# A change to a kernel

A Trainium2 kernel in Tile. Each change is traced through the code before it is run; then its result is given, and at the end why.

## The inputs

From the reference program:

~~~python
D_MODEL = 1024
BATCH = 1
SEQ = 1024
DEPTH = 1
CTX_LEN = 256
GRID_W = 64
D_CONV = 1024
CONV_W = 3
N_HEADS = 8
DK = 64
DV = 128
D_MLSTM = N_HEADS * DV
D_FF = 4 * D_MODEL
CHUNK = 128
N_DIR = 2
N_BRANCH = 2
EPS = 1e-6
STATE_SPLITS = (N_HEADS * DK, D_MLSTM, N_DIR * N_HEADS, N_DIR * N_HEADS)
REST_SPLITS = (N_HEADS * DK, D_MLSTM, D_CONV, D_CONV, D_CONV, N_BRANCH * D_MODEL)
COL_SPLITS = STATE_SPLITS + REST_SPLITS
D_IN = sum(COL_SPLITS)
N_STATE_COLS = sum(STATE_SPLITS)
COL_OFFSETS = tuple(np.cumsum(COL_SPLITS)[:-1].tolist())
STATE_OFFSETS = tuple(np.cumsum(STATE_SPLITS)[:-1].tolist())
F_GATE_OFFSET = N_HEADS * DK + D_MLSTM + N_DIR * N_HEADS
kernel_name = "hybrid_conv_mlstm_prefix_dit"
_drawn_inputs = setup_inputs
def setup_inputs(seed: int = 0) -> dict:
    key = jax.random.key(seed)
    ks = jax.random.split(key, 20)
    def nrm(k, shape, s):
        return jax.random.normal(k, shape, jnp.float32) * s
    b_in = nrm(ks[7], (DEPTH, D_IN), 0.02)
    b_in = b_in.at[:, F_GATE_OFFSET:F_GATE_OFFSET + N_DIR * N_HEADS].add(
        jnp.tile(jnp.linspace(3.0, 6.0, N_HEADS), N_DIR))
    return {
        "x": nrm(ks[0], (BATCH, SEQ, D_MODEL), 1.0),
        "c": nrm(ks[1], (BATCH, D_MODEL), 1.0),
        "ctx": nrm(ks[2], (BATCH, CTX_LEN, D_MODEL), 1.0),
        "c_ctx": nrm(ks[3], (D_MODEL,), 1.0),
        "w_mod": nrm(ks[4], (DEPTH, D_MODEL, 6 * D_MODEL), 0.5 * D_MODEL ** -0.5),
        "b_mod": nrm(ks[5], (DEPTH, 6 * D_MODEL), 0.02),
        "norm1_w": 1.0 + nrm(ks[6], (DEPTH, D_MODEL), 0.02),
        "w_in": nrm(ks[8], (DEPTH, D_MODEL, D_IN), D_MODEL ** -0.5),
        "b_in": b_in,
        "conv_w": nrm(ks[9], (DEPTH, CONV_W, D_CONV), 0.5),
        "mlstm_norm_w": 1.0 + nrm(ks[10], (DEPTH, D_MLSTM), 0.02),
        "w_conv_out": nrm(ks[11], (DEPTH, D_CONV, D_MODEL), D_CONV ** -0.5),
        "w_mlstm_out": nrm(ks[12], (DEPTH, D_MLSTM, D_MODEL), D_MLSTM ** -0.5),
        "w_out": nrm(ks[13], (DEPTH, D_MODEL, D_MODEL), D_MODEL ** -0.5),
        "norm2_w": 1.0 + nrm(ks[14], (DEPTH, D_MODEL), 0.02),
        "w_ff1": nrm(ks[15], (DEPTH, D_MODEL, D_FF), D_MODEL ** -0.5),
        "w_ff2": nrm(ks[16], (DEPTH, D_FF, D_MODEL), D_FF ** -0.5),
        "final_norm_w": 1.0 + nrm(ks[17], (D_MODEL,), 0.02),
    }
def setup_inputs(seed=0):
    import zlib
    import numpy as np
    out = dict(_drawn_inputs(seed))
    spreads = {}
    factors = {'ctx': 24.792,
     'c_ctx': 27.344,
     'norm1_w': 6.798,
     'mlstm_norm_w': 64.0,
     'norm2_w': 48.784,
     'final_norm_w': 8.045,
     'w_mlstm_out': 3.082}
    for name, (base, spread) in spreads.items():
        noise = np.random.default_rng([zlib.crc32(name.encode()), seed]).standard_normal(out[name].shape)
        drawn = base * np.exp(spread * noise) if base else spread * noise
        out[name] = __import__('jax').numpy.asarray(drawn.astype(out[name].dtype))
    for name, factor in factors.items():
        out[name] = (out[name] * factor).astype(out[name].dtype)
    return out
~~~

## The kernel

This version passes the check below. Parts that the changes do not touch are left out, as marked.

~~~python
from contextlib import ExitStack
import concourse.bass as bass
import concourse.tile as tile
from concourse import mybir
from concourse._compat import with_exitstack
F32 = mybir.dt.float32
F32R = mybir.dt.float32r
AF = mybir.ActivationFunctionType
ALU = mybir.AluOpType
PSUM = bass.MemoryType.PSUM
P = 128
D = 1024
KT = 8
T = 1024
TT = 8
NCTX = 2
H = 8
NF = 32
EPS = 1e-6
NPG = 36
NPG2 = 5
PAD_C, PAD_W, PAD_R = 96, 72, 54
PUMP = 1300.0
ORDER = (
    "m3 x2 x1 x3 h3 x0 h2 h0 n2 h1 m2 m0 r1 n3 m1 n0 r0 y1 k0 n1 m7 f0 y0 f1 m4 c0 c1 f2 m5 u0 m6 r2 r3 y2 m8 j0 c2 u1 m9 "
    "w0 f4 r4 f5 y3 w1 l0 u2 m11 y4 z0 m10 j1 m13 z1 f6 f3 c3 m12 g0 c4 u3 m14 u4 r5 v0 y5 g1 m15 j4 j3 c5 j2 r6 x4 g2 x6 "
    "y6 c6 u5 r7 j5 h4 b0 x7 u6 f7 y7 h7 j6 g3 x8 x5 c7 u7 v1 n7 v2 g4 g5 j7 g6 h6 g7 n4 h5 b1 h8 b2 n6 n5 x9 t1 e0 f15 f11 "
    "f12 h9 u12 n9 t2 u15 f10 u11 s2 f16 u10 f13 t0 s1 f14 s0 j11 t3 j10 n8 u13 u14 f20 f21 f17 j15 s3 j12 u16 u17 j17 u21 "
    "j16 g10 j14 u20 g11 g12 j13 f22 f24 t5 f27 f26 g13 j20 g14 u22 f23 u27 C0 s5 g15 f25 t4 g16 g17 s4 j22 t7 t6 e1 u23 "
# ... lines 30 to 35 stand in the diff
YC = 448
U_K, U_Q, U_O, U_X, U_GC, U_GB, U_MA, U_MB = 0, 4, 8, 16, 24, 32, 40, 48
NUNIT = 56
COLS = {}
_off = 0
for _name, _n in (("unit_b", NUNIT), ("n1", 8), ("n2", 8), ("mn", 8), ("cw", 24), ("bmod", 48), ("c2", 16)):
    COLS[_name] = (_off, _n)
    _off += _n
NCOL = _off
CST = {}
_off = 0
for _name, _n in (("ident", 128), ("mask", 256), ("ones", 128), ("ident2", 128), ("flip", 128), ("dsel", 128), ("t2", 64), ("tri", 256), ("e", 8), ("sel", 16), ("selt", 128), ("selc", 16), ("selct", 32), ("ec", 2), ("comb", 2)):
    if _name == "ident2":
        NCST0 = _off
    CST[_name] = (_off, _n)
    _off += _n
NCST = _off
@with_exitstack
# ... lines 54 to 81 stand in the diff
        return f"{s}_{uid[0]}"
    def page(shape, dt=F32, name="pg"):
        return pg.tile(shape, dt, tag="pg", name=nm(name))
    def half(name):
        return ws.tile([P, 512], F32, tag="half", name=nm(name), bufs=4)
    cols = cpool.tile([P, NCOL + PAD_C], F32, name="cols")[:, :NCOL]
    cst0 = cpool.tile([P, NCST0], F32, name="cst0")
    cst1 = page([P, NCST - NCST0], name="cst1")
    def col(name, i=0, n=1):
        o = COLS[name][0] + i
        return cols[:, o : o + n]
    def C(name):
        o, n = CST[name]
        if o < NCST0:
            return cst0[:, o : o + n]
        return cst1[:, o - NCST0 : o - NCST0 + n]
    ident, flip = C("ident"), C("flip")
    mask = C("mask").rearrange("p (d t) -> p d t", d=2)
    def split(src, hi, lo, eng_hi=None, eng_lo=None, pin=False):
        p, pinned[0] = pinned[0], pinned[0] or pin
        V.tensor_copy(hi, src) if eng_hi is V else A.activation(hi, src, AF.Copy)
        (eng_lo or G).tensor_tensor(lo, src, hi.bitcast(F32), op=ALU.subtract)
        pinned[0] = p
    def load_w_now(src, eng_lo=None, eng_hi=None):
        n = 1024
        st = ws.tile([P, n], F32, tag="wst", name=nm("wst"))
        dma(st, src, pin=False)
        hi = ws.tile([P, n], F32R, tag="whi", name=nm("whi"))
        lo = ws.tile([P, n], F32R, tag="wlo", name=nm("wlo"))
        split(st, hi, lo, eng_hi, eng_lo)
        return hi, lo
    stream, ready = [], []
    def fetch(n=1):
        while stream and len(ready) < n:
            ready.append(load_w_now(*stream.pop(0)))
    def take():
        fetch(1)
        w = ready.pop(0)
# ... lines 120 to 124 left out
    def pump_one():
        if beside:
            for f in beside.pop(0):
                keep(f)()
        while pumps:
# ... lines 130 to 132 left out
            except StopIteration:
                pumps.pop(0)
# ... lines 135 to 139 left out
    def keep(f):
        def call(*a, **kw):
            p, pinned[0] = pinned[0], True
            f(*a, **kw)
            pinned[0] = p
        return call
# ... lines 146 to 150 left out
    wm = ps_es.enter_context(tc.tile_pool(name="wm", bufs=2))
# ... lines 152 to 167 left out
    G.memset(sil32, 0.0)
# ... lines 169 to 173 left out
    def wide(st, eng_hi=None, eng_lo=None):
        hi, lo = page([P, 1024], F32R, "whi"), page([P, 1024], F32R, "wlo")
        split(st, hi, lo, eng_hi, eng_lo, pin=True)
        return hi, lo
    def load_wide(src, **kw):
        st = page([P, 1024], name="wst")
        dma(st, src)
        return wide(st, **kw)
    def load_wide_s(src, **kw):
        st = ws.tile([P, 1024], F32, tag="wst", name=nm("wst"))
        dma(st, src)
        return wide(st, **kw)
    def rstd_of(xt, scratch):
        ss = ws.tile([P, 1], F32, tag="ss", name=nm("ss"))
        keep(A.activation)(scratch, xt, AF.Square, accum_out=ss)
        sd = ws.tile([P, 1], F32, tag="sd", name=nm("sd"))
        A.activation(sd, ss, AF.Sqrt, bias=eps_c, scale=1.0 / D)
# ... lines 191 to 193 left out
    def transposed(tiles, k):
        b = bank(("m0", "o", "m1", "o")[k % 4])
        for j, t in enumerate(tiles):
            PE.transpose(b[:, j * P : (j + 1) * P], xs[t][:, k * P : (k + 1) * P], ident)
# ... lines 198 to 207 left out
    def mod_rows(k):
        b = bank("o")[:, 0:256]
        for n in (2 * k, 2 * k + 1):
            w = loads.pop(n)
            for j in range(4):
                PE.matmul(b[32 * j : 32 * j + 32, :], sil32[:, 4 * (n % 2) + j, :], w[:, j * 256 : j * 256 + 256], start=n % 2 == 0, stop=n % 2 == 1, skip_group_check=True)
        return b
    def mod_cols(k, r):
        for s_ in range(2):
            PE.matmul(mcol[:, 4 * k + 2 * s_ : 4 * k + 2 * s_ + 2], r[:, s_ * P : (s_ + 1) * P], comb, start=True, stop=True)
        V.tensor_tensor(mod1[:, :, :, k], mcol[:, 4 * k : 4 * k + 4].rearrange("p (s v) -> p v s", s=2), bmod1[:, :, k][:, None, :].to_broadcast([P, 2, 2]), op=ALU.add)
        V.tensor_scalar(mod1[:, :, 1, k], mod1[:, :, 1, k], 1.0, col("n1", k), op0=ALU.add, op1=ALU.mult)
    hh_ = [page([P, T], F32R, "hh") for _ in range(KT)]
    hl_ = [page([P, T], F32R, "hl") for _ in range(KT)]
    def modulate(src, hi, sh, sc, i, keep=None):
        tmp = keep if keep is not None else half("mtmp")[:, : src.free_size()]
        if i % 2 and keep is None:
            A.activation(tmp, src, AF.Identity, bias=sh, scale=sc)
        else:
            V.tensor_scalar(tmp, src, sc, sh, op0=ALU.mult, op1=ALU.add)
# ... lines 228 to 230 left out
    def modulate_split(src, hi, lo, sh, sc, i, keep=None):
        tmp = modulate(src, hi, sh, sc, i, keep)
        if hi is not None:
            (G if i % 2 else V).tensor_tensor(lo, tmp, hi.bitcast(F32), op=ALU.subtract)
# ... lines 235 to 237 left out
    def gemm_unit(w, act, rate=1.0):
        o = [bank(), bank()]
        for hf in range(2):
            for k in range(KT):
                for i, (a, b) in enumerate(PASS):
                    PE.matmul(o[hf], w[a][:, k * P : (k + 1) * P], act[b][k][:, hf * 512 : hf * 512 + 512], start=k == 0 and i == 0, stop=k == KT - 1 and i == 2)
                pump(650 * rate)
        return o
    hT = (hh_, hl_)
    def gemm_k(w, act, hf, o, k):
        for i, (a, b) in enumerate(PASS):
            for w_, o_ in zip(w, o):
                PE.matmul(o_, w_[a][:, k * P : (k + 1) * P], act[b][k][:, hf * 512 : hf * 512 + 512], start=k == 0 and i == 0, stop=k == KT - 1 and i == 2)
# ... lines 251 to 269 left out
    def blocks(name, bufs):
        return *[page([P, 7, 129], name=name) for _ in range(2)], wm.tile([P, 2, 129], F32, tag=name + "7", name=nm(name + "7"), bufs=bufs)
# ... lines 272 to 279 left out
    def v_out(p):
        vb = wm.tile([P, 256], F32, tag="vb", name=nm("vb"), bufs=1)
        if p:
            dma(vb, rows_d[0:1, p * 256 : p * 256 + 256].to_broadcast([P, 256]), pin=False)
        va = blocks("va", 2)
        vc = wm.tile([P, 2, 2, 129], F32, tag="vc", name=nm("vc"), bufs=1)
        for t_ in va:
            G.memset(t_[:, :, 128:129], 1.0)
        G.memset(vc[:, :, :, 128:129], 1.0)
# ... lines 289 to 297 left out
    def begin_v(p):
        wts = []
        fetch(2)
        for _ in range(2):
            hi, lo = [w.rearrange("p (k n) -> p k n", n=256) for w in ready.pop(0)]
# ... lines 303 to 305 left out
    def chunk_v(p, c, vs):
        _, _, _, wts, n = vs
        o = bank()
        for k in range(KT):
# ... lines 310 to 314 left out
            for i, (a, b) in enumerate(((0, 0), (0, 1), (1, 0))):
                PE.matmul(o[:, :n], acts[a], wts[k][b], start=k == 0 and i == 0, stop=k == KT - 1 and i == 2)
# ... lines 317 to 319 left out
    def chunk_out(p, c, vs, o):
        va, vc, vb, _, _ = vs
        for hs_, dst in both(va, c) if c < 8 else [(slice(0, 2), vc[:, :, c - 8])]:
            V.tensor_tensor(dst[:, :, 0:128], o[:, 0:256].rearrange("p (h v) -> p h v", h=2)[:, hs_], vb.rearrange("p (h v) -> p h v", h=2)[:, hs_], op=ALU.add)
# ... lines 324 to 335 left out
    def proj_k(p):
# ... lines 337 to 344 left out
        for k in range(KT):
            for i, (a, b) in enumerate(PASS):
                PE.matmul(o[:, :256], w[a][:, k * P : (k + 1) * P], (hch, hcl)[b][k // 4][:, cs_(k)], start=k == 0 and i == 0, stop=k == KT - 1 and i == 2)
# ... lines 348 to 350 left out
    def proj_q(p):
        q2 = [page([P, 2, 512], name="q2") for _ in range(2)]
# ... lines 353 to 365 left out
    def gates():
# ... lines 367 to 369 left out
        sm = [page([P, 1024], name="sm") for _ in range(3)]
# ... lines 371 to 376 left out
        u, v, r, rc, lf = [small(160) for _ in range(5)]
        A.activation(u, f, AF.Abs)
        A.activation(u, u, AF.Exp, scale=-1.0)
        V.tensor_scalar(v, u, 1.0, None, op0=ALU.add)
        V.tensor_scalar(r, v, -1.0, None, op0=ALU.add)
        V.tensor_tensor(r, u, r, op=ALU.subtract)
        V.reciprocal(rc, v)
        V.tensor_tensor(r, r, rc, op=ALU.mult)
        A.activation(v, v, AF.Ln)
        V.tensor_tensor(r, r, v, op=ALU.add)
        V.scalar_tensor_tensor(lf, f, 0.0, r, op0=ALU.min, op1=ALU.subtract)
        yield
        o = bank("u")
        for d in range(2):
            PE.matmul(o[:, d * 64 : d * 64 + 64], tri[:, d], lf[:, d * 64 : d * 64 + 64], start=True, stop=True)
            b0 = 128 + d * 16
            PE.matmul(o[:, b0 : b0 + 16], tri[:, d], lf[:, b0 : b0 + 16], start=True, stop=False)
            here, there = (8, 0) if d == 0 else (0, 8)
            PE.matmul(o[:, b0 + here : b0 + here + 8], ones, lf[:, b0 + there : b0 + there + 8], start=False, stop=True)
        o2 = bank("m0")
        PE.matmul(o2[:, 0:2], lf[:, 0:128], ones[:, 0:2], start=True, stop=True)
        PE.matmul(o2[0:32, 2:4], lf[:, 128:160], ones[:, 0:2], start=True, stop=True)
# ... lines 399 to 407 left out
        PE.matmul(o[:, 0:256], ga[:, 0:128], IF, start=True, stop=True)
        PE.matmul(o[0:32, 256:384], ga[:, 128:160], ident, start=True, stop=True)
# ... lines 410 to 424 left out
        PE.matmul(o[0:16, 0:16], C("sel"), eb, start=True, stop=True)
        PE.matmul(o[0:16, 16:19], C("selc")[0:32], ec[0:32], start=True, stop=True)
# ... lines 427 to 436 left out
        PE.matmul(o[:, 0:8], C("selt")[0:16], mp[0:16, 0:8], start=True, stop=True)
        PE.matmul(o[:, 8:40], ones[0:16], dg[0:16], start=True, stop=True)
        sel, mpr, ne, dec = small(8), small(1), small(1), small(1)
        V.tensor_tensor(sel, o[:, 0:8], E, op=ALU.mult)
        V.tensor_reduce(mpr, sel, axis=mybir.AxisListType.X, op=ALU.add)
# ... lines 442 to 444 left out
        V.tensor_scalar(dg2, ident, ne, None, op0=ALU.mult)
        A.activation(dec, mpr, AF.Exp, bias=ne)
# ... lines 447 to 451 left out
        PE.transpose(o[:, 128:256], q, ident)
        PE.matmul(o[:, 0:128], ones, dg2, start=True, stop=True)
# ... lines 454 to 463 left out
        PE.matmul(o[:, 0:128], ts, flip, start=True, stop=True)
        PE.matmul(o[:, 128:192], flip, ts[:, 64:128], start=True, stop=True)
        PE.matmul(o[:, 192:256], C("dsel"), td, start=True, stop=True)
        V.tensor_copy(nmr[64:128, 0], o[64:128, 0:128])
        A.activation(nmr[:, 1], nmr[:, 0], AF.Exp, bias=mpr)
        dma(nmd.rearrange("i r t -> r i t"), nmr, pin=False)
# ... lines 470 to 475 left out
    for t_ in wqz:
        G.memset(t_, 0.0)
    def mlstm(p, va, vc, kT, kcT, q2):
        h0 = 2 * p
        cs = blocks("cs", 1)
        def weighted_k(src, wk):
            kt_ = bank("u")
            PE.transpose(kt_[:, 0:128], src, ident)
            kw = wm.tile([P, 2, 2, 64], F32, tag="kw", name=nm("kw"))
            V.tensor_tensor(
                kw, kt_[:, 0:128].rearrange("p (h k) -> p h k", h=2)[:, :, None, :].to_broadcast([P, 2, 2, 64]),
                wk.rearrange("p d h -> p h d")[:, :, :, None].to_broadcast([P, 2, 2, 64]), op=ALU.mult)
            return kw.rearrange("p h d k -> p h (d k)")
        kwc = [weighted_k(kcT[:, c * P : (c + 1) * P], wkc[:, :, c, h0 : h0 + 2]) for c in range(2)]
        kw = weighted_k(kT[:, 0:P], gv["wk"][:, :, 0, h0 : h0 + 2])
        uo = bank("o")
        for hh in range(2):
            for c in range(2):
                PE.matmul(uo[:, hh * 129 : hh * 129 + 129], kwc[c][:, hh], vc[:, hh, c, :], start=c == 0, stop=c == 1)
        uv = uo[:, 0:258].rearrange("p (h v) -> p h v", h=2)
        for c, r_ in ((0, slice(0, 64)), (7, slice(64, 128))):
            for hs_, dst in both(cs, c):
                V.tensor_copy(dst[r_], uv[r_, hs_])
        yield
        us = blocks("us", 1)
        for c in range(8):
            kn = weighted_k(kT[:, (c + 1) * P : (c + 2) * P], gv["wk"][:, :, c + 1, h0 : h0 + 2]) if c < 7 else None
            uo = bank("o")
            for hh in range(2):
                PE.matmul(uo[:, hh * 129 : hh * 129 + 129], kw[:, hh], blk(va, c, hh), start=True, stop=True)
            for hs_, dst in both(us, c):
                A.copy(dst, uo[:, 0:258].rearrange("p (h v) -> p h v", h=2)[:, hs_])
            kw = kn
            yield
        def prep(c):
# ... lines 511 to 514 left out
            dma(e, nmv[0, :, c, h0 : h0 + 2, :].unsqueeze(0).to_broadcast([P, 2, 2, 128]), pin=False)
            w = wm.tile([P, 2, 128], F32, tag="w", name=nm("w"))
            for d in range(2):
                dma(w[d * 64 : d * 64 + 64], nmv[1, d : d + 1, c, h0 : h0 + 2, :].to_broadcast([64, 2, 128]), pin=False)
# ... lines 519 to 523 left out
            for d in range(2):
                ds_ = slice(d * 64, d * 64 + 64)
                G.tensor_tensor(wz[ds_, :, d, :], w[ds_], q2[c // 4][ds_, :, (c % 4) * P : (c % 4) * P + P], op=ALU.mult)
            return e, wz
        def scores(c, e):
            sd = []
            mt = bank(("m0", "m1")[c % 2])
            PE.matmul(mt[:, 0:256], kT[:, c * P : (c + 1) * P], qzz[0][:, c % 2].rearrange("p h t -> p (h t)"), start=True, stop=True)
            for hh in range(2):
                sdt = wm.tile([P, 2, 128], F32, tag="sdt", name=nm("sdt"), bufs=3)
                keep(V.tensor_tensor)(sdt, mt[:, None, hh * P : hh * P + P].to_broadcast([P, 2, 128]), e[:, :, hh], op=ALU.mult)
                sd.append(sdt)
# ... lines 536 to 546 left out
        hs = [page([P, 8, 128], name="hs") for _ in range(2)]
        ssq = wm.tile([P, 2, 8], F32, tag="ssq", name=nm("ssq"), bufs=2)
        for c in range(8):
# ... lines 550 to 552 left out
            for hh in range(2):
                ot = bank("o")
                for d in range(2):
                    os_ = ot[:, d * 129 : d * 129 + 129]
                    PE.matmul(os_, sd[hh][:, d], blk(va, c, hh), start=True, stop=False)
                    PE.matmul(os_, wz[:, hh, d, :], blk(cs, c, hh), start=False, stop=True)
                ots.append(ot)
            if c < 7:
                sd = scores(c + 1, pr[c + 1][0])
            if c < 6:
                pr.append(prep(c + 2))
# ... lines 564 to 576 left out
        A.activation(ssq, ssq, AF.Sqrt, bias=eps_c, scale=1.0 / 128)
        V.reciprocal(ssq, ssq)
        for hh in range(2):
            h = h0 + hh
            hT_ = hs[hh].rearrange("p c v -> p (c v)")
            for c0 in range(0, 8, 4):
                for c in range(c0, c0 + 4):
                    G.tensor_scalar(hs[hh][:, c, :], hs[hh][:, c, :], ssq[:, hh, c : c + 1], None, op0=ALU.mult) if c % 2 else A.activation(hs[hh][:, c, :], hs[hh][:, c, :], AF.Copy, scale=ssq[:, hh, c : c + 1])
                yield
                b = bank("u")
                for c in range(c0, c0 + 4):
                    PE.transpose(b[:, (c - c0) * P : (c - c0 + 1) * P], hs[hh][:, c, :], ident)
# ... lines 589 to 594 left out
    q20 = [page([P, 2, 512], name="q2") for _ in range(2)]
# ... lines 596 to 599 left out
    def feat(g, k):
        v, sl = (0, slice(g * 512, g * 512 + 512)) if g < 2 else (1, cs_(k))
        hi, lo = (hh_[k], hl_[k]) if g < 2 else (hch[k // 4], hcl[k // 4])
# ... lines 603 to 609 left out
        A.activation(xh, xs[t], AF.Square, accum_out=ss)
        sd = ws.tile([P, 1], F32, tag="sd", name=nm("sd"))
        A.activation(sd, ss, AF.Sqrt, bias=eps_c, scale=1.0 / D)
        made["h", t] = xh, sd
    def hat(t):
        xh, sd = made.pop(("h", t))
        rs = ws.tile([P, 1], F32, tag="rs", name=nm("rs"))
        V.reciprocal(rs, sd)
        V.tensor_scalar(xh, xs[t], rs, None, op0=ALU.mult)
        xs[t] = xh
    def item(i):
# ... lines 621 to 624 left out
        elif op in "bz":
            lows.pop((op, n), int)()
        elif op == "r":
            made[op, n] = mod_rows(n)
        elif op == "y":
            r = half("mrow")[:, 0:256]
            V.tensor_copy(r, made.pop(("r", n)))
            made[op, n] = r
        elif op == "c":
            mod_cols(n, made.pop(("y", n)))
# ... lines 635 to 640 left out
        elif op == "f":
            if n == 20:
                for h_ in (hch, hcl):
                    h_ += [page([P, 1024], F32R, "hc") for _ in range(2)]
            made[op, n] = transposed(TILES[g], k)
        elif op == "u":
            hi, _, sh, sc = feat(g, k)
            made[op, n] = modulate(made.pop(("f", n)), hi, sh, sc, k)
        elif op == "j":
            hi, lo, _, _ = feat(g, k)
            (G if k % 2 else V).tensor_tensor(lo, made.pop(("u", n)), hi.bitcast(F32), op=ALU.subtract)
        elif op == "w":
# ... lines 653 to 657 left out
            wkq.append((hi, lo))
# ... lines 659 to 665 left out
        elif op == "v":
            wv0.extend(load_v0(n))
        elif op == "t":
            made[op, n] = chunk_v(0, n, vs0)
        elif op == "s":
            chunk_out(0, n, vs0, made.pop(("t", n)))
# ... lines 672 to 679 left out
    pinned[0] = True
    for i in ORDER.split():
        item(i)
    pinned[0] = False
    pumps.append(gates())
    qzz.append(half("qzz").rearrange("p (i h t) -> p i h t", i=2, h=2))
    G.memset(qzz[0], 0.0)
    kT, kcT = proj_k(0)
    pumps.append(mlstm(0, *vs0[:2], kT, kcT, q20))
    for p in range(1, 4):
# ... lines 690 to 692 left out
        pumps.append(mlstm(p, va, vc, kT, kcT, q2))
    L, R = slice(0, 512), slice(512, 1024)
    homes = {}
    def home(n_, i, n, make, dt=F32, shape=(P, 1024)):
        if (n_, i % n) not in homes:
            homes[n_, i % n] = make(list(shape), dt, n_)
# ... lines 699 to 707 left out
        V.tensor_tensor(o, a, b, op=ALU.subtract)
    def add(o, a, b):
        V.tensor_tensor(o, a, b, op=ALU.add)
    def quads(name, n):
        return [dpool.tile([n, P, w], F32, name=f"{name}{i}") for i, w in enumerate((512, 1024, 1024, 1024))]
    class Pairs:
        FACTOR = {1: ("a", 0, "B11"), 2: ("a", 4, "B21"), 3: ("s34", 4, "B22"), 4: ("d", 0, "T4"), 5: ("s12", 0, "T1"), 6: ("s12", 4, "T2"), 7: ("s34", 0, "T3")}
        def __init__(self, pre, n, rows, ops, early, e11, u4, e22, e12, e21, post):
            self.pre, self.n, self.rows, self.ops, self.early = pre, n, rows, ops, early
            self.e11, self.u4, self.e22, self.e12, self.e21, self.post = e11, u4, e22, e12, e21, post
            self.raw, self.aw, self.us, self.xb, self.wb, self.vb = {}, {}, {}, {}, {}, {}
        def home(self, n_, *a, **kw):
            return home(self.pre + n_, *a, **kw)
        def load_row(self, p, i, own=False):
# ... lines 722 to 725 left out
            dma(st, self.rows(p)[i], pin=pinned[0])
            self.raw.setdefault(p, []).append(st)
# ... lines 728 to 730 left out
        def first_row(self, p):
            hi, lo = [self.home(t_, p, 2, lambda s_, d_, _: in_ws(s_, d_, t_), F32R) if p >= self.early else page([P, 1024], F32R, t_) for t_ in ("whi", "wlo")]
            split(self.raw[p][0], hi, lo, eng_lo=V)
            self.aw[p, "a"] = hi, lo
        def second_block(self, p):
            c = self.raw[p][1]
            t = self.home("a22", p, 2, page, F32R, (P, 2, 512)) if p else page([P, 2, 512], F32R, "a22")
            split(c[:, R], t[:, 0], t[:, 1], eng_lo=V)
            self.aw[p, "d"] = t[:, 0], t[:, 1]
        def sums(self, p):
            a, c = self.raw.pop(p)
# ... lines 742 to 746 left out
        def sums_row(self, p, i):
# ... lines 748 to 752 left out
            split(self.aw[p, "f"][i], hi, lo, eng_lo=V)
# ... lines 754 to 757 left out
        def product(self, p, m, o, more=False):
            n_, k0, b_ = self.FACTOR[m]
            w = self.aw[p, n_]
            for k in range(4):
                for i, (a, b) in enumerate(PASS):
                    keep(PE.matmul)(o, w[a][:, (k0 + k) * P : (k0 + k + 1) * P], self.ops[b_, k][b], start=not more and k == 0 and i == 0, stop=k == 3 and i == 2, skip_group_check=True)
# ... lines 764 to 768 left out
        def m2(self, p):
            self.product(p, 2, self.xb[p], more=True)
            self.e11(p, self.xb.pop(p))
# ... lines 772 to 777 left out
            self.product(p, 7, self.wb[p])
        def m5(self, p):
            z = fbank()
            self.product(p, 5, z)
            u4 = self.u4(p)
            add(u4, z, self.us[p])
            self.e22(p, self.wb[p], u4)
            if p in self.vb:
                self.e12(p, self.vb.pop(p))
        def m3(self, p):
            v = fbank()
            self.product(p, 3, v)
            if p in self.wb:
                self.e12(p, v)
            else:
                self.vb[p] = v
        def m4(self, p):
# ... lines 795 to 802 stand in the diff
                self.m1(p)
                if p == self.early:
                    self.end_d(p - 1)
                self.post(p - 1)
                self.m6(p)
                each(p)
                if n:
                    self.first_row(n)
                    self.second_block(n)
                    if n + 1 < self.n:
                        self.load_pair(n + 1)
                self.m2(p)
                if n:
                    self.sums(n)
                if n is None and last:
                    last()
                self.m7(p)
                each(p)
                self.m5(p)
                if n:
                    self.sums_row(n, 0)
                self.m3(p)
                each(p)
                if n:
                    self.sums_row(n, 1)
                self.m4(p)
# ... lines 829 to 839 left out
    def o_unit(h):
# ... lines 841 to 851 left out
        else:
            right_rows(bq, h - 4, first_rows.pop(h - 4), r, *[page([P, T], name="bsum") for _ in range(2)])
    hops = {}
    for k in range(4):
        hops["B11", k] = hh_[k][:, L], hl_[k][:, L]
        hops["B21", k] = hh_[4 + k][:, L], hl_[4 + k][:, L]
        hops["B22", k] = hh_[4 + k][:, R], hl_[4 + k][:, R]
        hops["T1", k] = hh_[k][:, R], hl_[k][:, R]
    GATES = [(U_MB, 0), (U_O, 2), (U_MB, 1), (U_O, 3), (U_MB, 2), (U_MB, 3)] + [(U_MA, j) for j in range(4)]
    HPAIRS = GATES + [(u, j) for j in range(4) for u in (U_X, U_GC, U_GB)]
    ROWS = "Hx Ha Ha Ha Ha Hx Ha Hx Ha Hx".split()
    sgd = {u: dpool.tile([KT, P, D], F32, name=f"sg{u}") for u in (U_MB, U_MA)}
    hrow, hu4 = {}, {}
    def hb(p, i):
        u, j = HPAIRS[p]
        return col("unit_b", u + j + 4 * i)
    def rows_of(p, i):
        u = HPAIRS[p][0]
        n_ = ROWS[p] if p < len(GATES) else "Hx" if u in (U_X, U_GC) else "Ha"
        return home(n_, i, 2, page)
    def times(dst, o, b):
        V.scalar_tensor_tensor(dst, o, b, dst, op0=ALU.add, op1=ALU.mult)
    def h11(p, o):
        u, c = HPAIRS[p][0], rows_of(p, 0)
# ... lines 876 to 881 left out
    def hu4_(p):
        hu4[p] = half("u4") if HPAIRS[p][0] in (U_GC, U_GB) else rows_of(p, 0)[:, R]
        return hu4[p]
    def h22(p, w, u4):
        u, d = HPAIRS[p][0], rows_of(p, 1)
# ... lines 887 to 894 left out
    def h12(p, v):
        u, j = HPAIRS[p]
        c, u4 = rows_of(p, 0), hu4.pop(p)
# ... lines 898 to 907 left out
    def h21(p, w, u2):
        u, j = HPAIRS[p]
# ... lines 910 to 920 left out
    def hpost(p):
        u, j = HPAIRS[p]
# ... lines 923 to 929 left out
                V.scalar_tensor_tensor(av[:, :, 0:63], xv[:, :, 1:64], col("cw", 16 + n), av[:, :, 0:63], op0=ALU.mult, op1=ALU.add)
        elif u == U_O:
            c, d, f12, f34 = [home(n_, i, 2, page) for n_ in ("Ha", "Hx") for i in range(2)]
            for r, t_ in ((c, f12), (d, f34)):
                V.tensor_tensor(r, r, t_, op=ALU.mult)
            right_rows(bq, j, c, d, f12, f34)
        elif u == U_GB:
            right_rows(aq, j, home("Ha", 0, 2, page), home("Ha", 1, 2, page), home("Hx", 0, 2, page), home("Hx", 1, 2, page))
    HE = 1
    hp = Pairs("H", len(HPAIRS), lambda p: [w_unit[HPAIRS[p][0] + HPAIRS[p][1] + 4 * i] for i in range(2)], hops, HE, h11, hu4_, h22, h12, h21, hpost)
    ft = {}
    def f_(i, k):
        return ft[i][k // 2][:, k % 2, :]
    def join(i, k0, s):
        def first(k):
            if k == 0:
                ft[i] = [page([P, 2, 512], name="ft") for _ in range(2)]
            dma(f_(i, k), hh_[k0 + k][:, s].bitcast(F32))
        def second(k):
            tc.keep_in_program_order(nc.gpsimd.dma_start(f_(i, k), hl_[k0 + k][:, s].bitcast(F32), accum_op=ALU.add))
        return [(lambda k=k: first(k), lambda k=k: second(k)) for k in range(4)]
    def h_operand(i, f, ks=range(4)):
        for k in ks:
            if (i, k) not in hops:
                hi, lo = page([P, 2, 512], F32R, "oh"), page([P, 2, 512], F32R, "ol")
                for j in range(2):
                    hops[i, k + j] = hi[:, j, :], lo[:, j, :]
            split(f_(f, k), *hops[i, k], eng_lo=V)
    joins = join("B22", 4, R) + join("B12", 0, R) + join("B11", 0, L)
    beside += [[] for _ in range(BESIDE)]
    for n_ in range(len(joins) + 2):
        beside.append([f for f in (joins[n_][0] if n_ < len(joins) else None, joins[n_ - 2][1] if n_ >= 2 else None) if f])
    beside += [[] for _ in range(8)]
    at = BESIDE + 11
    for k in range(4):
# ... lines 965 to 970 stand in the diff
                hp.load_row(0, i, own=True)
            hp.first_row(0)
            hp.second_block(0)
            hp.sums(0)
        o_unit(h)
    while beside:
# ... lines 977 to 982 stand in the diff
    pg2 = ctx.enter_context(tc.tile_pool(name="pg2", bufs=NPG2))
    def page2(shape, dt=F32, name="pg2"):
        return pg2.tile(shape, dt, tag="pg2", name=nm(name))
    m2 = cpool.tile([P, 4, 8], F32, name="m2")
    ones_c = cpool.tile([P, 2], F32, name="ones_c")
    V.memset(ones_c, 1.0)
    def mod_rest():
        acc = page2([P, D], name="macc")
        st = in_mst([P, D], F32, "mst")
        for s in range(4):
            for k in range(KT):
                dma(st, w_mod[k * P : (k + 1) * P, s * D : (s + 1) * D])
                yield
                if k == 0:
                    V.tensor_scalar(acc, st, sil[:, k, 0:1], None, op0=ALU.mult)
                else:
                    V.scalar_tensor_tensor(acc, st, sil[:, k, 0:1], acc, op0=ALU.mult, op1=ALU.add)
            yield
            b = fbank()
            for k in range(KT):
                PE.matmul(b[:, 2 * k : 2 * k + 2], acc[:, k * P : (k + 1) * P], ones_c, start=True, stop=True)
            V.tensor_tensor(m2[:, s], b[:, 0 : 2 * KT : 2], col("bmod", 16 + 8 * s, 8), op=ALU.add)
            if s == 2:
                V.scalar_tensor_tensor(m2[:, 2], m2[:, 2], 1.0, col("n2", 0, 8), op0=ALU.add, op1=ALU.mult)
    def grow(s, bs):
        g = page([P, D], name="grow")
        for hf in range(2):
            for k in range(4):
# ... lines 1011 to 1022 stand in the diff
        fturn[0] += 1
        return fb[(fturn[0] - 1) % 8]
    hp.load_pair(1)
    hp.m1(0)
    hp.m3(0)
    h_operand("T2", "B22")
    hp.m2(0)
    hp.m7(0)
    h_operand("T1", "B12")
    hp.m6(0)
    for k in range(4):
        sub(f_("B21", k), f_("B21", k), f_("B22", k))
    hp.m5(0)
    h_operand("T4", "B21")
    hp.first_row(1)
    hp.second_block(1)
    hp.sums(1)
    hp.sums_row(1, 0)
    hp.load_pair(2)
    hp.m4(0)
    hp.sums_row(1, 1)
    pumps.append(mod_rest())
    def each(p):
        if p > HE and HPAIRS[p][0] not in (U_GB, U_O):
            pump_one()
        if HPAIRS[p][0] == U_O and p not in hrow:
            hrow[p] = [home("Hx", i, 2, page) for i in range(2)]
            for i in range(2):
                dma(hrow[p][i], hsd[HPAIRS[p][1] + 4 * i])
        if p == len(HPAIRS) - 2:
# ... lines 1053 to 1059 left out
    def ring(n_, i, dt, n=4):
        return home("2" + n_, i, n, lambda s_, d_, _: (in_ws if i % n < 2 else page)(s_, d_, n_), dt)
    def gw(k, i):
        return home(f"Gw{i}", k, 4, page)
    def g_gather(i):
        g, m, k = gsteps[i]
        w, q, _ = gemms[g]
# ... lines 1067 to 1074 left out
        l_ = {1: a[:, L], 6: st[:, L], 2: b[:, L], 7: a[:, L], 5: a[:, R], 4: b[:, R], 3: b[:, L]}[m]
        if m == 6:
            sub(a[:, L], a[:, L], a[:, R])
            sub(st[:, L], b[:, R], a[:, L])
        elif m == 7:
            sub(b[:, L], b[:, L], b[:, R])
            add(b[:, L], b[:, L], a[:, L])
        elif m == 5:
            add(a[:, R], a[:, R], b[:, R])
        gst[i] = l_, st[:, R]
    def g_prepare(i):
        hi, lo = ring("whi", i, F32R), ring("wlo", i, F32R)
        for src, s in zip(gst.pop(i), (L, R)):
            split(src, hi[:, s], lo[:, s], eng_lo=V)
        gmade[i] = hi, lo
    def g_first():
        for i in range(AHEAD):
# ... lines 1092 to 1098 stand in the diff
    gate = {}
    t2 = [None] * KT
    Mp = {}
    def gated(g, n, s, first):
        t = gate[g, n][:, s]
        st_ = [first] if first else []
        if g:
            st_.append(lambda: add(t2[n][:, s], t2[n][:, s], t))
        return st_
    def joined(hf, n):
        if (hf, n // 2) not in Mp:
            Mp[hf, n // 2] = page([P, 2, 512], F32R, "Mh"), page([P, 2, 512], F32R, "Ml")
        hi, lo = Mp[hf, n // 2]
        split(t2[n][:, hf * 512 : hf * 512 + 512], hi[:, n % 2], lo[:, n % 2], eng_lo=V)
    def mul(o, a, b):
        V.tensor_tensor(o, a, b, op=ALU.mult)
    def block(n_, j, pool=page):
# ... lines 1116 to 1119 left out
    for i, (g, m, k) in enumerate(gsteps):
# ... lines 1121 to 1125 left out
        ab = gmade.pop(i)
        for j in range(4):
            for n_, (a, b) in enumerate(PASS):
                keep(PE.matmul)(X[j], ab[a][:, j * P : (j + 1) * P], ab[b][:, R], start=m not in (2, 4) and k == 0 and n_ == 0, stop=k == 3 and n_ == 2, skip_group_check=True)
# ... lines 1130 to 1135 left out
        for _ in range(-(-len(later) // (4 - k))):
            later.pop(0)()
        if i == 16:
            hpost(len(HPAIRS) - 1)
# ... lines 1140 to 1145 left out
        for j in range(4):
            if m == 1:
                A.copy(U2[j], X[j])
            elif m == 6:
                later.append(lambda j=j, X=X: add(U2[j], X[j], U2[j]))
            elif m == 2:
                later += gated(g, j, L, lambda j=j, X=X, g=g: mul(gate[g, j][:, L], X[j], gate[g, j][:, L]))
            elif m == 7:
                later.append(lambda j=j, X=X: add(V22[j], X[j], U2[j]))
            elif m == 5:
                U4 = [half("u4") for _ in range(4)] if j == 0 else U4
                later.append(lambda j=j, X=X, U4=U4: add(U4[j], X[j], U2[j]))
                later.append(lambda j=j, X=X: add(V22[j], X[j], V22[j]))
            elif m == 4:
                later.append(lambda j=j, X=X: add(U2[j], X[j], U2[j]))
            elif m == 3:
                later.append(lambda j=j, X=X, U4=U4: add(U4[j], X[j], U4[j]))
        if m == 2 and g:
            later += [lambda n=n: joined(0, n) for n in range(4)]
        if m == 5:
            for j in range(4):
                later += gated(g, 4 + j, R, lambda j=j, g=g: mul(gate[g, 4 + j][:, R], V22[j], gate[g, 4 + j][:, R]))
        elif m == 4:
            for j in range(4):
                later += gated(g, 4 + j, L, lambda j=j, g=g: mul(gate[g, 4 + j][:, L], U2[j], gate[g, 4 + j][:, L]))
            if g:
                later += [lambda n=n: joined(0, n) for n in range(4, KT)]
        elif m == 3:
            for j in range(4):
                later += gated(g, j, R, lambda j=j, g=g, U4=U4: mul(gate[g, j][:, R], U4[j], gate[g, j][:, R]))
    later += [lambda n=n: joined(1, n) for n in range(KT)]
    leave("G")
# ... lines 1178 to 1184 stand in the diff
    f0 = [page([P, 2, 512], name="f0") for _ in range(4)]
    f1 = []
    ops = {}
    def feat2(fs, k):
        return fs[k // 2][:, k % 2, :]
    def part(i, k):
        return ops[i, k]
    def operand(i, src, later=False, **kw):
        todo = []
        for k in range(0, 4, 2):
            hi, lo = page([P, 2, 512], F32R, "oh"), page([P, 2, 512], F32R, "ol")
            for j in range(2):
                ops[i, k + j] = hi[:, j, :], lo[:, j, :]
                todo.append(lambda k=k, j=j: split(src(k + j), *part(i, k + j), eng_lo=V, **({n: e[j] for n, e in kw.items()})))
                if not later:
                    todo.pop(0)()
        return todo
    def out_proj(tg, hf, besides=()):
        s_ = slice(hf * 512, hf * 512 + 512)
        bs = [fbank() for _ in range(4)]
        for q in range(4):
            w = take()
            for kk in range(2):
                k = 2 * q + kk
                for j, b in enumerate(bs):
                    t = 4 * tg + j
                    for i, (a_, w_) in enumerate(PASS):
                        PE.matmul(b, Mp[tg, k // 2][a_][:, k % 2, j * P : (j + 1) * P], w[w_][:, kk * 512 : kk * 512 + 512], start=k == 0 and i == 0, stop=k == KT - 1 and i == 2)
            if besides:
                besides[q]()
        for j, b in enumerate(bs):
# ... lines 1216 to 1218 left out
            (G if j % 2 else V).tensor_tensor(x1[t][:, s_], x1[t][:, s_], tmp, op=ALU.add)
    def norm2(tg):
        hats = []
        for t in range(4 * tg, 4 * tg + 4):
# ... lines 1223 to 1225 left out
            hats.append(xh)
            store(x1s[t], x1[t])
        return hats
    def h2_feature(hats, fs, k, b, e=None):
        for j, xh in enumerate(hats):
            PE.transpose(b[:, j * P : (j + 1) * P], xh[:, k * P : (k + 1) * P], ident)
# ... lines 1232 to 1243 left out
    fe = 3
    def f11(p, o):
        fc[p] = home("Ffc", p, 2, page) if p >= fe else page([P, 1024], name="fc")
        A.activation(fc[p][:, L], o, AF.Relu)
    def f22(p, w, u4):
        fd[p] = home("Ffd", 0, 1, page) if p >= fe - 1 else page([P, 1024], name="fd")
# ... lines 1250 to 1262 left out
    def fpost(p):
        c, d = fc.pop(p), fd.pop(p)
# ... lines 1265 to 1271 left out
    fp = Pairs("F", NP, lambda p: [w_f1[p], w_f1[p + NP]], ops, fe, f11, lambda p: fc[p][:, R], f22, f12, f21, fpost)
    def some(n):
        for _ in range(n):
            if later:
                later.pop(0)()
    load_x1(0)
    out_proj(0, 0, (lambda: some(12), lambda: some(4), lambda: g1.append(grow(0, fb[4:6])), lambda: some(4)))
    load_x1(1)
    out_proj(0, 1)
    for i in range(2):
        fp.load_row(0, i, own=True)
    hats = norm2(0)
    out_proj(1, 0, (lambda: fp.first_row(0), lambda: fp.load_row(1, 0, own=True), lambda: fp.second_block(0), lambda: (fp.sums(0), fp.second_row(0))))
    for k in range(KT):
        h2_feature(hats, f0, k, fbank())
    fp.load_row(1, 1, own=True)
    fp.load_row(2, 0, own=True)
    out_proj(1, 1, (
        lambda: (fp.first_row(1), fp.second_block(1)),
        lambda: operand("B11", lambda k: feat2(f0, k), eng_hi=(A, V)),
# ... lines 1292 to 1302 stand in the diff
    for k in range(4):
        for j in (k, 4 + k):
            h2_feature(hats, f1, j, fb[fe + (2 * k + j // 4) % (8 - fe)], A)
        sub(t1(k), b12(k), t1(k))
        sub(t2_(k), b22(k), t1(k))
        if k:
            parts_.pop(0)()
    parts_.pop(0)()
    for i in range(2):
        fp.load_row(2, i)
    fp.sums_row(1, 0)
    for k in range(4):
        sub(b12(k), b22(k), b12(k))
    fp.m2(0)
    fp.m2(1)
    operand("T3", b12)
    fp.m2(2)
# ... lines 1320 to 1335 left out
    fp.sums_row(2, 1)
    fp.load_pair(3)
    fp.m3(1)
    fp.m4(0)
    fp.end_d(0)
    fp.m4(1)
    fp.end_d(1)
    fp.m6(2)
    fp.post(0)
    fp.m7(2)
    fp.m5(2)
    fp.first_row(3)
    fp.second_block(3)
    fp.sums(3)
    fp.sums_row(3, 0)
    fp.m3(2)
    fp.post(1)
# ... lines 1353 to 1358 stand in the diff
    def quarter(q, k, dst=None):
        if dst is None:
            if k % 2 == 0:
                wq[q, k // 2] = page([P, 2, 512], name="wq")
            dst = wq[q, k // 2][:, k % 2, :]
        r = (k + NP * (q // 2)) * P
        dma(dst, w_f2[r : r + P, (q % 2) * 512 : (q % 2) * 512 + 512])
    def wblock(q, k):
        return wq[q, k // 2][:, k % 2, :]
    steps = [(m, k) for m in (1, 5, 2, 6, 7, 3, 4) for k in range(NP)]
    sums2, made2 = {}, {}
    def gather(i):
        m, k = steps[i]
        st = ring("wst", i, F32, 6)
        t_, h_ = SRC[m]
        dma(st[:, L], fq[t_][k][:, h_ * 512 : h_ * 512 + 512])
        b = st[:, R]
# ... lines 1376 to 1397 left out
    def prepare(i):
        m, k = steps[i]
        st, b = sums2.pop(i)
        hi, lo = ring("whi", i, F32R), ring("wlo", i, F32R)
        if m in (2, 7, 4):
            split(st, hi, lo, eng_lo=V)
        else:
            split(st[:, L], hi[:, L], lo[:, L], eng_lo=V)
            split(b, hi[:, R], lo[:, R], eng_lo=V)
        made2[i] = hi, lo
    def step(i, ts, o, more):
        m, k = steps[i]
        ab = made2[i]
        for j in ts:
            for n_, (a, b) in enumerate(PASS):
                keep(PE.matmul)(o[j], ab[a][:, j * P : (j + 1) * P], ab[b][:, R], start=not more and k == 0 and n_ == 0, stop=k == NP - 1 and n_ == 2, skip_group_check=True)
    CUT = 288
    last_banks = Y[2][:, :CUT], Y[3][:, : 512 - CUT]
    def last_tile(i, c):
# ... lines 1417 to 1419 left out
        for n_, (a, b) in enumerate(PASS):
            keep(PE.matmul)(last_banks[c], ab[a][:, 3 * P : 4 * P], ab[b][:, cols_], start=k == 0 and n_ == 0, stop=k == NP - 1 and n_ == 2, skip_group_check=True)
    AHEAD = 3
    def four(name):
        t = [page2([P, 2, 512], name=name) for _ in range(2)]
        return [t[j // 2][:, j % 2, :] for j in range(4)]
    def gated_sum(t, s, o, u=None):
        tmp = []
        def first():
            tmp.append(half("ftmp"))
            V.tensor_tensor(tmp[0], o, u if u is not None else g2[:, s], op=ALU.add if u is not None else ALU.mult)
        steps_ = [first]
        if u is not None:
            steps_.append(lambda: V.tensor_tensor(tmp[0], tmp[0], g2[:, s], op=ALU.mult))
        steps_.append(lambda: V.tensor_tensor(x1[t][:, s], x1[t][:, s], tmp[0], op=ALU.add))
        return steps_
    def load_rows(ts):
        for t in ts:
            x1[t] = page([P, D], name="x1")
            dma(x1[t], x1s[t])
    def finish(t):
        y = page([P, D], name="y")
        rs = rstd_of(x1[t], y)
        V.scalar_tensor_tensor(y, x1[t], rs, fw, op0=ALU.mult, op1=ALU.mult)
        store(out[t * P : (t + 1) * P, :], y)
    def first_steps():
        for i in range(AHEAD):
# ... lines 1447 to 1453 stand in the diff
    assert not later
    for i in range(tail):
        m, k = steps[i]
        if i + AHEAD + 1 < len(steps):
            gather(i + AHEAD + 1)
        prepare(i + AHEAD)
        o = Y if m in (5, 6, 3) else X
        if m == 4:
            step(i, range(3), o, True)
            for c in range(2):
                last_tile(i, c)
        else:
            step(i, range(4), o, m == 2)
        if i == 1:
            fp.post(NP - 1)
            ua, ub = four("ua"), four("ub")
# ... lines 1470 to 1477 left out
        for _ in range(2 if m == 3 else 1):
            if later:
                later.pop(0)()
        if k == NP - 1:
            assert not later
# ... lines 1483 to 1498 left out
            elif m == 3:
                a, b, c, d = [gated_sum(j, R, Y[j], ub[j]) for j in (2, 3, 0, 1)]
                a.pop(0)()
                b.pop(0)()
# ... lines 1503 to 1506 left out
    for j in range(4):
# ... lines 1508 to 1514 left out
        G.tensor_tensor(xf[:, R], x1[t][:, R], fw[:, R], op=ALU.mult)
# ... lines 1516 to 1539 left out
        dma(out[t * P : (t + 1) * P, :], y, pin=False)
# ... lines 1541 to 1601 left out
def kernel(**inputs):
# ... lines 1603 to 1609 left out
    for name, a in _layout({k: _np.asarray(v) for k, v in inputs.items()}).items():
        arrays[f"in_{name}_dram"] = a
        args.append(nc.dram_tensor(f"in_{name}_dram", a.shape, _mybir.dt.from_np(a.dtype), kind="ExternalInput").ap())
    args.append(nc.dram_tensor("out_0_dram", (T, D), F32, kind="ExternalOutput").ap())
# ... lines 1614 to 1617 left out
~~~

## The check

Each version is built for the chip and then run in the instruction-level simulator with its race detector on. The run must end, and the outputs must be finite and agree with the reference within bounds. A version can fail by a data race, a semaphore race, a deadlock, NaN or inf, wrong values, a read of memory that it has not written, or a refusal by the build. The simulator fills memory that was never written with NaN and refuses most reads of bytes that still belong to an earlier tile. Tile gives a tile its slot at its first write; tiles of one tag take their slots in the order in which the code first writes them, while other ready work may be reordered; a deadlock over slots is found when the kernel is built.

## Change 1, to the kernel above

~~~diff
--- before.py
+++ after.py
@@ -30,6 +30,9 @@
     "j27 u24 j21 u25 j23 s7 j25 s6 j24 u26 j26 t9 t8 s8 s9 "
 )
 MOD_RATE = 0.16
+EARLY = None
+HEADS = None
+PAIRS = None
 PLAIN_O = (0, 4, 1, 5)
 BESIDE = 6
 O_RATE = 1.2
@@ -54,28 +57,52 @@
 def tile_block(ctx: ExitStack, tc: tile.TileContext, x, cx, w_mod1, w_mod, w_v0, w_v, w_unit, w_conv, w_mls, w_o, w_f1, w_f2, cols_d, rows_d, cst_d, out):
     nc = tc.nc
     pinned = [False]
+    held = []
+    class Held(dict):
+        def __init__(self):
+            self.n, self.last = {}, None
+        def put(self, letter, f):
+            if letter != "P" or self.last != "P":
+                self.n[letter] = self.n.get(letter, -1) + 1
+            self.last = letter
+            self.setdefault(f"{letter}{self.n[letter]}", []).append(f)
+    def hold():
+        held.append(Held())
+        pinned[0] = True
+    def issue(order):
+        kept = held.pop()
+        order = order.split() if order else list(kept)
+        assert sorted(order) == sorted(kept), set(order) ^ set(kept)
+        for t in order:
+            for f in kept[t]:
+                f()
     class Engine:
-        def __init__(self, e):
-            self.e = e
+        def __init__(self, e, letter):
+            self.e, self.letter = e, letter
         def __getattr__(self, name):
             f = getattr(self.e, name)
             def call(*a, **kw):
+                if held:
+                    held[-1].put(self.letter, lambda: call(*a, **kw))
+                    return
                 i = f(*a, **kw)
                 if pinned[0]:
                     tc.keep_in_program_order(i)
-                return i
             return call
-    V, A, G, PE, SY = Engine(nc.vector), Engine(nc.scalar), Engine(nc.gpsimd), Engine(nc.tensor), nc.sync
+    V, A, G, PE, SY = Engine(nc.vector, "V"), Engine(nc.scalar, "A"), Engine(nc.gpsimd, "G"), Engine(nc.tensor, "P"), Engine(nc.sync, "S")
     cpool = ctx.enter_context(tc.tile_pool(name="cpool", bufs=1))
     dpool = ctx.enter_context(tc.tile_pool(name="dpool", bufs=1, space=bass.MemoryType.DRAM))
     pg = ctx.enter_context(tc.tile_pool(name="pg", bufs=NPG))
     ws = ctx.enter_context(tc.tile_pool(name="ws", bufs=2))
     def store(dst, src):
-        nc.gpsimd.dma_start(dst, src)
+        if held:
+            G.dma_start(dst, src)
+        else:
+            nc.gpsimd.dma_start(dst, src)
     def dma(dst, src, pin=True):
-        i = SY.dma_start(dst, src)
-        if pin:
-            tc.keep_in_program_order(i)
+        p, pinned[0] = pinned[0], pin
+        SY.dma_start(dst, src)
+        pinned[0] = p
     uid = [0]
     def nm(s):
         uid[0] += 1
@@ -795,8 +822,8 @@
             self.product(p, 4, self.wb[p], more=True)
         def end_d(self, p):
             self.e21(p, self.wb.pop(p), self.us.pop(p))
-        def steady(self, p0, last=None, each=lambda p: None):
-            for p in range(p0, self.n):
+        def steady(self, p0, last=None, each=lambda p: None, end=None):
+            for p in range(p0, end or self.n):
                 n = p + 1 if p + 1 < self.n else None
                 if p > self.early:
                     self.end_d(p - 1)
@@ -965,6 +992,7 @@
         beside[at + k].append(lambda k=k: sub(f_("B22", k), f_("B22", k), f_("B12", k)))
         beside[at + 2 + k].append(lambda k=k: h_operand("T3", "B22", (k,)))
         beside[at + 4 + k].append(lambda k=k: (sub(f_("B12", k), f_("B12", k), f_("B11", k)), add(f_("B22", k), f_("B22", k), f_("B11", k))))
+    hold()
     for h in PLAIN_O:
         if h == PLAIN_O[-1]:
             for i in range(2):
@@ -977,6 +1005,8 @@
         pump_one()
     drain()
     assert not beside
+    issue(HEADS)
+    pinned[0] = False
     qzz.clear()
     ps_es.close()
     psg2.append(ctx.enter_context(tc.tile_pool(name="psg2", bufs=5, space=PSUM)))
@@ -1011,12 +1041,12 @@
                 PE.transpose(bs[hf][:, k * P : (k + 1) * P], m2[:, s, 4 * hf + k : 4 * hf + k + 1].to_broadcast([P, P]), ident)
             A.copy(g[:, hf * 512 : hf * 512 + 512], bs[hf])
         return g
+    hold()
     hp.second_row(0)
     steps_ = join("B21", 4, L)
     for i in range(2):
         for f in steps_:
             f[i]()
-    pinned[0] = True
     fb = [bank() for _ in range(8)]
     fturn = [0]
     def fbank():
@@ -1092,7 +1122,11 @@
             g_gather(i)
             g_prepare(i)
         g_gather(AHEAD)
-    hp.steady(HE, g_first, each)
+    hp.steady(HE, each=each, end=4)
+    issue(PAIRS)
+    hp.steady(4, each=each, end=len(HPAIRS) - 2)
+    hold()
+    hp.steady(len(HPAIRS) - 2, g_first, each)
     hp.end_d(len(HPAIRS) - 1)
     c_ = fturn[0] % 8
     sets = [fb[(c_ + i) % 8] for i in range(4)], [fb[(c_ + 4 + i) % 8] for i in range(4)]
@@ -1178,7 +1212,6 @@
     leave("2")
     fturn[0] = 0
     fb = sets[0] + sets[1]
-    pinned[0] = False
     g1 = []
     x1 = [None] * TT
     x1s = dpool.tile([TT, P, D], F32, name="x1s")
@@ -1292,11 +1325,10 @@
         lambda: (fp.first_row(2), fp.raw.pop(2), fp.sums(1)),
         lambda: operand("B21", lambda k: feat2(f0, 4 + k), eng_hi=(A, V)),
     ))
-    pinned[0] = True
     hats = norm2(1)
     for p in range(fe):
         fp.m1(p)
-    f1 += [page([P, 2, 512], name="f1") for _ in range(4)]
+    f1.extend(page([P, 2, 512], name="f1") for _ in range(4))
     t2f = [page([P, 2, 512], name="t2f") for _ in range(2)]
     b12, b22, t1, t4, t2_ = (lambda k: feat2(f1, k)), (lambda k: feat2(f1, 4 + k)), (lambda k: feat2(f0, k)), (lambda k: feat2(f0, 4 + k)), (lambda k: feat2(t2f, k))
     parts_ = operand("T2", t2_, later=True)
@@ -1353,6 +1385,8 @@
     fp.load_pair(4)
     fp.sums_row(3, 1)
     fp.m4(2)
+    fp.steady(fe, end=fe + 2)
+    issue(EARLY)
     X, Y = fb[0:4], fb[4:8]
     SRC = {1: (0, 0), 2: (1, 0), 4: (1, 1), 5: (2, 0), 6: (2, 1), 7: (3, 0), 3: (3, 1)}
     wq = {}
@@ -1447,7 +1481,7 @@
             gather(i)
             prepare(i)
         gather(AHEAD)
-    fp.steady(fe, first_steps)
+    fp.steady(fe + 2, first_steps)
     fp.end_d(NP - 1)
     LAST = 4
     tail = len(steps) - LAST
~~~

### Trace

1. The diff, hunk by hunk.
- Constants: `EARLY`, `HEADS`, `PAIRS`, all `None`.
- New `held`, `Held`, `hold()`, `issue(order)`. `Engine` gets a letter, `call` defers when `held` is non-empty and no longer returns `i`. `SY` becomes an `Engine`.
- `store` goes through `G.dma_start` when held. `dma` sets `pinned[0] = pin` around `SY.dma_start`.
- `steady` gets `end`.
- `hold()` before the `PLAIN_O` loop, `issue(HEADS)` and `pinned[0] = False` after `drain()`.
- `hold()` before `hp.second_row(0)`, one `pinned[0] = True` removed.
- `hp.steady` cut into pairs 1-3, 4-19, 20-21, with `issue(PAIRS)` and a third `hold()`.
- One `pinned[0] = False` and one `pinned[0] = True` removed around the output projection.
- `f1 +=` becomes `f1.extend(...)`.
- `fp.steady(fe, end=fe + 2)` and `issue(EARLY)` are placed before `X, Y`. The later call starts at `fe + 2`.
- No pool, tag, `bufs`, shape or semaphore is changed. The order in which instructions are traced is touched everywhere.

2. Does replay recurse? `issue` starts with `kept = held.pop()`. The three windows do not nest: hold/`HEADS`, hold/`PAIRS`, hold/`EARLY`. At replay `held` is empty, so `call` falls through to `f(*a, **kw)`. `a` and `kw` are locals of each `call`, so every lambda keeps its own operands.

3. Does replay keep program order? `order = list(kept)` is dict insertion order. For the sequence V, P, P, A, P, `put` gives keys V0, P0, P0, A0, P1. Every non-P call increments `self.n[letter]` and gets a fresh key. A P call joins the previous key only when `self.last == "P"`, so only adjacent matmuls merge. `self.n` and `self.last` are attributes, not dict keys, so the assert compares equal lists. Calls through `V, A, G, PE, SY` replay in their original relative order.

4. What bypasses the hold? Any call on raw `nc.*` is traced at once, ahead of everything deferred. `store` is covered by `if held: G.dma_start(dst, src)`. One raw call is printed, in `join`:
`tc.keep_in_program_order(nc.gpsimd.dma_start(f_(i, k), hl_[k0 + k][:, s].bitcast(F32), accum_op=ALU.add))`
This is `second(k)`. Its partner `first(k)` is `dma(f_(i, k), hh_[k0 + k][:, s].bitcast(F32))`, which now goes through `SY` and is deferred. The question is whether `join` steps run inside a hold.

5. Second window, by hand. After `hold()`: `steps_ = join("B21", 4, L)`, then `for i in range(2): for f in steps_: f[i]()`.
- i=0, k=0: `ft["B21"]` gets two new pages of `[P, 2, 512]` fp32, tag `pg`. The copy `hh_[4][:, 0:512]` into page 0, half 0 is stored as an S key and not traced.
- i=0, k=1..3: copies from `hh_[5]`, `hh_[6]`, `hh_[7]` are deferred too.
- i=1, k=0: the accumulating DMA from `hl_[4][:, 0:512]` into page 0, half 0 is traced now.
- i=1, k=3: the same from `hl_[7]` into page 1, half 1.
- The four plain copies are traced only at `issue(PAIRS)`.

Before the change, each half was written by the copy and then added to. Now the add is the first access to those bytes under the name `ft`.

6. What does that add touch? The Trainium skill, DMA: Bandwidth & Descriptors, states that an accumulating DMA reads its destination and writes it later. The destination page has just taken its slot from the 36-slot `pg` ring, and no instruction has written it under this tile. The read meets either unwritten bytes or bytes of an earlier page. The simulator refuses most reads of bytes that belong to an earlier tile.

7. First window, which comes earlier. `beside` holds `BESIDE` = 6 empty entries, then 14 entries for 12 joins (B22, B12, B11, four each). Entry `n_` runs `joins[n_][0]` and `joins[n_ - 2][1]`.
- `n_`=0: `first(0)` of B22 allocates `ft["B22"]`, and its copy is deferred.
- `n_`=2: `second(0)` of B22 is traced at once into page 0, half 0.
- `n_`=6: `second(0)` of B12.
- `n_`=13: `second(3)` of B11.

`beside` is filled just before `hold()`. The printed lines between hold no pump, and `while beside: pump_one()` lies before `issue(HEADS)`. `keep(f)()` only toggles `pinned`. So all 12 accumulates are traced ahead of their copies. The first one is B22, k=0, with source `hl_[4][:, 512:1024]`. That source was written in the `ORDER` phase, so the source is valid and only the destination is not.

8. Is it a race? Tile tracks dependencies by the tile's access history in trace order. The later plain copy writes the same bytes, so it is ordered after the accumulate as write-after-write. The two DMAs are ordered, but the wrong way round.

9. If the destination read were let through, the copy would overwrite the sum and leave `ft` = `hh_` alone, without the low part `hl_`. Any NaN or stale bytes would be erased before `sub` and `h_operand` read them. The operands T1 to T4 would lose their low bits, an error of fp32r rounding size. That is a second, later and smaller fault.

10. Slots. The accumulates now take `pg` slots first: 6 pages for B22, B12 and B11, ahead of the pages that `o_unit` and the `mlstm` tail write in the window. `right_rows` needs pages while those six are live. The live count cannot be formed, because `o_unit`, `drain` and the `mlstm` tail are left out. A slot deadlock at build is possible but not shown. In the second window the two B21 pages move only past `hp.second_row(0)`.

11. Pinning. At replay `pinned[0]` is True from `hold()`, so deferred `pin=False` DMAs and unpinned work become pinned. They are pinned in trace order, and every data wait points to an earlier instruction, so pinning alone forms no cycle of data waits. Outside a hold, `dma` sets `pinned[0] = pin`, which matches the old `if pin`.

12. Splits of `steady`. `HPAIRS` has 10 + 12 = 22 pairs. The ranges 1-3, 4-19 and 20-21 cover 1..21 once each. `n` still uses `self.n`, so `last` fires only at p=21, where `g_first` is passed. For `fp`, pairs 3 and 4 move ahead of `X, Y = ...` and the definitions that follow. The printed lines there issue nothing. Lines 1376-1397 sit inside `gather`, which is only defined at that point.

13. `call` now returns `None`. The printed lines use no engine return value except the old `dma`, which is rewritten. Left-out lines are not guessed at. `f1.extend` builds the same four pages. `ps_es.close()` comes after `issue(HEADS)`, so the deferred `wm` accesses are traced while that pool is open.

14. Weighing. The fault of steps 5 to 7 is certain on every schedule, since it lies in trace order: the raw `nc.gpsimd.dma_start` accumulates into an `ft` page before its first plain write. It is first met at B22, k=0. The slot deadlock of step 10 is only possible. The lost low part of step 9 would show only at the final comparison, and it could stay within bounds. The forecast is a refused read of bytes not written under that tile.

Verdict before the run: it reads memory that it has not written, or goes out of bounds (chance of passing: 14 in 100).

### Result

The version read memory that it had not written, or went out of bounds.

~~~text
RuntimeError: Attempt to read data for sbuf tensor ft_786_4109 (id: 550) accessed memory that's potentially conflicting with
  - q2_562_3005 (line 111, id: 408)
~~~

## Trying a fix

Steps 4 and 7 found this fault: the raw accumulate in `second(k)` overtakes its deferred copy. Tile ft_786_4109 (id 550) is read on bytes last held by q2_562_3005 (id 408). The add must be deferred in order, as `store` already is; step 5 shows the same line in the second window.

~~~diff
--- before.py
+++ after.py
@@ -974,5 +974,5 @@
             dma(f_(i, k), hh_[k0 + k][:, s].bitcast(F32))
         def second(k):
-            tc.keep_in_program_order(nc.gpsimd.dma_start(f_(i, k), hl_[k0 + k][:, s].bitcast(F32), accum_op=ALU.add))
+            keep(G.dma_start)(f_(i, k), hl_[k0 + k][:, s].bitcast(F32), accum_op=ALU.add)
         return [(lambda k=k: first(k), lambda k=k: second(k)) for k in range(4)]
     def h_operand(i, f, ks=range(4)):
~~~

Through `G` the accumulate is stored under its own key behind the plain copy, so replay traces the copy first and the add waits for it. `pinned[0]` is True at both replays, so its pin is kept. All printed `join` steps use this line. What remains is the possible slot deadlock from work that the holds newly pin, or a raw call in a left-out line; the program order is now the old one, which makes both less likely. Chance of passing: 84 in 100.

The patched version passed the check.

The pass confirms that deferring the accumulate behind its copy closes the refused read; the patched version was not run on a chip. The patch cures the fault and gives up nothing of the change. `keep` acts only while the entry is recorded, so the pin at replay comes from the True that `hold()` set. No slot deadlock showed. The printed code shows no other raw call to mend.

## Why change 1 failed

The Trainium skill, DMA: Bandwidth & Descriptors, states that an accumulate reads its destination and writes it later, so the plain write must be traced first. The same raw line stands in the passing kernel. There `dma` issued immediately, which kept the copy ahead of the add.

A chip would be harmed too, by the code: the copy lands last and overwrites the sum, so the `hl_` part is lost. The size of that error is not run.

The trace in hindsight. The forecast was right. Steps 4 to 7 decided it, and they hold. The last sentence of step 1 is too wide: the `ORDER` phase is traced before the first `hold()`, and with `HEADS`, `PAIRS` and `EARLY` all `None` the replay keeps the order of step 3, so only calls that bypass the wrapper inside a hold change place.

The result settles step 6's alternative: the bytes belonged to an earlier page, `q2`. It settles step 10's doubt: the build found no slot deadlock in the failing version, since the simulator ran, and none in the patched version. Step 7's pick of B22, k=0 rests partly on left-out lines of `pump_one` and of `o_unit`, which the `PLAIN_O` loop calls, and the message does not confirm it. Step 9's second fault, the lost `hl_` part, has the same cause and is absent from the patched version; its size is not run.

To carry over. When a change defers instructions through an engine wrapper, list every raw `nc.*` call that runs inside the deferred window. Check that it does not overtake a deferred instruction that writes what it reads, or that reads or writes what it writes. An accumulating DMA counts as a reader of its destination, so the plain write must be traced first.
